# A change to a kernel

A Trainium2 kernel in raw Bass. Each change is traced through the code before it is run; then its result is given, and at the end why.

## The inputs

From the reference program:

~~~python
D_MODEL = 1024
BATCH = 1
SEQ = 256
DEPTH = 2
N_MIXERS = 2
N_LRU_LAYERS = (DEPTH + 1) // 2
N_POOL_LAYERS = DEPTH // 2
D_FF = 11 * D_MODEL // 4
D_RNN = 5 * D_MODEL // 4
LRU_HEADS = 16
LRU_HEAD_DIM = D_RNN // LRU_HEADS
CONV_WIDTH = 4
LRU_C = 8.0
POOL_WINDOWS = (2, 4, 8, 16)
POOL_GROUPS = len(POOL_WINDOWS)
POOL_GROUP_DIM = D_MODEL // POOL_GROUPS
PLE_DIM = 256
RMS_EPS = 1e-6
DA_HEADS = 4
DA_QK_DIM = 64
DA_V_DIM = 2 * DA_QK_DIM
DA_QK_WIDTH = DA_HEADS * 2 * DA_QK_DIM
DA_WIDTH = DA_HEADS * DA_V_DIM
ROPE_THETA = 500000.0
ROT_DIM = DA_QK_DIM // 4
Q_BLOCK = 128
HG_HEADS = 4
HG_K_DIM = 128
HG_V_DIM = 128
HG_K_WIDTH = HG_HEADS * HG_K_DIM
HG_V_WIDTH = HG_HEADS * HG_V_DIM
HG_CHUNK = 64
FFN_HIDDEN = -(-8 * D_MODEL // (3 * 256)) * 256
NORM_EPS = 1e-6
IN_SIZES = (DA_QK_WIDTH, DA_QK_WIDTH, DA_WIDTH,
            HG_K_WIDTH, HG_K_WIDTH, HG_K_WIDTH, HG_V_WIDTH, HG_V_WIDTH,
            D_MODEL, D_MODEL)
IN_WIDTH = sum(IN_SIZES)
def setup_inputs(seed=0):
    out = dict(first_inputs(seed))
    for name, value in second_inputs(seed + 1).items():
        if name != "x":
            out[name + "_2"] = value
    return out
def setup_inputs(seed=0):
    import zlib
    import numpy as np
    out = dict(_drawn_inputs(seed))
    spreads = {}
    factors = {'lru_b_a': 24.319,
     'lru_b_x': 8.0,
     'da_norm_2': 4.692,
     'hg_norm_2': 7.232,
     'ffn_norm_2': 2.906,
     'final_norm_2': 8.271}
    for name, (base, spread) in spreads.items():
        noise = np.random.default_rng([zlib.crc32(name.encode()), seed]).standard_normal(out[name].shape)
        drawn = base * np.exp(spread * noise) if base else spread * noise
        out[name] = __import__('jax').numpy.asarray(drawn.astype(out[name].dtype))
    for name, factor in factors.items():
        out[name] = (out[name] * factor).astype(out[name].dtype)
    return out
~~~

## The kernel

This version passes the check below. Parts that the changes do not touch are left out, as marked.

~~~python
from contextlib import ExitStack
import numpy as np
import concourse.bass as bass
from concourse import mybir
F32 = mybir.dt.float32
F32R = mybir.dt.float32r
I32 = mybir.dt.int32
U8 = mybir.dt.uint8
ALU = mybir.AluOpType
ACT = mybir.ActivationFunctionType
AX_X = mybir.AxisListType.X
P = 128
S = 256
T = S // P
D = 1024
KT = D // P
F = 2816
R = 1280
RT = R // P
# ... lines 20 to 23 left out
FC = 256
CH = F // FC
RAW = 3
RING = 3
AHEAD = 2
HEADS = 4
LEVELS = (128, 64, 32, 16, 8, 4, 2, 1)
POOL_WINDOWS = (2, 4, 8, 16)
ROT = 8
TWO_PI = 6.283185307179586
PI_HI, PI_MID = 6.28125, 0.0019350051879882812
PI_LO = TWO_PI - PI_HI - PI_MID
ROUND = 12582912.0
# ... lines 37 to 42 stand in the diff
L_XB = 2560
L_XC = L_XB + RT * (S + 3) + 2
L_GELU = L_XC + RT * S
L_IG = L_GELU + RT * S
BAND = L_IG + RT * S
POOL_M, POOL_B, POOL_S = 4096, 6144, 7168
Z, Q_B, V_B, A_QK, A_V, G_B, GATE_A, GATE_B = 2048, 4096, 5120, 6144, 8192, 9216, 10240, 12288
# ... lines 50 to 58 left out
def head_pieces():
    out = []
    for head in range(8):
        row = 0
        while row < HD:
# ... lines 64 to 66 left out
            row += n
    return out
def build(nc, a, out):
    ctx = ExitStack()
    def sb(name, shape, dt=F32):
        return ctx.enter_context(nc.sbuf_tensor(name, shape, dt))
    def sem(name):
        return ctx.enter_context(nc.semaphore(name))
    with ctx:
        raw = sb("raw", [P, RAW, BW])
# ... lines 77 to 84 stand in the diff
        gain_col = sb("gain_col", [P, 13, KT])
        ident = sb("ident", [P, P])
        level_mask = sb("level_mask", [P, len(LEVELS), P], U8)
        scr = sb("scr", [P, SCRATCH])
        stat = sb("stat", [P, 132])
        rrow = sb("rrow", [P, S])
        conv_w = sb("conv_w", [P, 4, RT])
        lru_c = sb("lru_c", [P, 4, RT])
        cpos = sb("cpos", [P, 6, RT])
        eps = sb("eps", [P, 2])
# ... lines 95 to 99 left out
        psA = ctx.enter_context(nc.psum_tensor("psA", [P, 4, 512], F32))
        psD = ctx.enter_context(nc.psum_tensor("psD", [P, 4, 512], F32))
        def view(at, *shape):
            n = int(np.prod(shape))
            v = scr[:, at:at + n]
            names = "abcd"[:len(shape)]
            if len(shape) == 1:
                return v
            return v.rearrange(f"p ({' '.join(names)}) -> p {' '.join(names)}", **dict(zip(names[1:], shape[1:])))
        xn = view(XN, T, D)
        tmp_att = view(PROB, T * 512)
        level_words = view(POOL_M, len(LEVELS), P).bitcast(I32)
# ... lines 112 to 117 stand in the diff
        consts_loaded, gain_loaded = sem("consts_loaded"), sem("gain_loaded")
        band_zeroed, band_loaded = sem("band_zeroed"), sem("band_loaded")
        p_loaded, pool_loaded, mix_loaded = sem("p_loaded"), sem("pool_loaded"), sem("mix_loaded")
        ident_loaded, first_gain_loaded, gains_loaded, gains_turned, gains_ready = sem("ident_loaded"), sem("first_gain_loaded"), sem("gains_loaded"), sem("gains_turned"), sem("gains_ready")
        h_ready, ssq_ready, mean_ready, rms_ready = sem("h_ready"), sem("ssq_ready"), sem("mean_ready"), sem("rms_ready")
        hg_ready, turner_ready = sem("hg_ready"), sem("turner_ready")
# ... lines 124 to 129 stand in the diff
        prod_hi_ready, prod_lo_ready = sem("prod_hi_ready"), sem("prod_lo_ready")
        dve_step, act_step = sem("dve_step"), sem("act_step")
        eps_ready, cpos_exp, cpos_ready = sem("eps_ready"), sem("cpos_exp"), sem("cpos_ready")
        xb_ready, xc_ready, gates_done, gates_ready = sem("xb_ready"), sem("xc_ready"), sem("gates_done"), sem("gates_ready")
        tanh_ready, decay_ready, mult_ready = sem("tanh_ready"), sem("decay_ready"), sem("mult_ready")
        gate_in, rows_biased = sem("gate_in"), sem("rows_biased")
        gelu_ready, y_ready, sig_ready = sem("gelu_ready"), sem("y_ready"), sem("sig_ready")
        angles_ready, rope_ready = sem("angles_ready"), sem("rope_ready")
        proj_evac, forget_evac = sem("proj_evac"), sem("forget_evac")
        gap_ready, soft_ready, kk_ready = sem("gap_ready"), sem("soft_ready"), sem("kk_ready")
        lb_in, lb_out = sem("lb_in"), sem("lb_out")
        decay_in, decay_out = sem("decay_in"), sem("decay_out")
        scaled_ready, pair_done, pair_taken = sem("scaled_ready"), sem("pair_done"), sem("pair_taken")
        rec_done, rec_square, rec_sum, rec_rms, rec_ready = sem("rec_done"), sem("rec_square"), sem("rec_sum"), sem("rec_rms"), sem("rec_ready")
        roped, qk_turned, qkT_ready = sem("roped"), sem("qk_turned"), sem("qkT_ready")
        scores_done, max_ready, exp_ready, w_ready = sem("scores_done"), sem("max_ready"), sem("exp_ready"), sem("w_ready")
        w_turned, wT_ready, att_done, att_rows = sem("w_turned"), sem("wT_ready"), sem("att_done"), sem("att_rows")
        att_square, att_sum, att_rms, att_ready = sem("att_square"), sem("att_sum"), sem("att_rms"), sem("att_ready")
        lam_in, lam_exp = sem("lam_in"), sem("lam_exp")
        merged, rows_done = sem("merged"), sem("rows_done")
        stored = sem("stored")
# ... lines 151 to 185 left out
        NP, NL = len(PROJ), len(LEVELS)
# ... lines 187 to 194 left out
        def _(sp):
# ... lines 196 to 198 left out
            def load(n_at, n, src):
                if isinstance(n_at, int):
                    if n_at >= RAW:
                        sp.wait_ge(lo_ready, n_at - RAW + 1)
                else:
                    sp.wait_ge(lo_ready, n_at - (RAW - 1))
                sp.dma_start(dst(n, src), src).then_inc(raw_landed[n % RAW], 16)
            for stage, nxt in zip(plan, plan[1:] + [("end",)]):
                kind = stage[0]
                if kind == "ffn":
# ... lines 209 to 212 left out
                    with sp.Fori(0, (CH - 3) // 2) as j:
                        for e in range(2):
                            up = wg[:, bass.ds((2 * j + (e + 2)) * FC, FC)], wu[:, bass.ds((2 * j + (e + 2)) * FC, FC)]
# ... lines 216 to 249 left out
        def _(pool):
            band = view(BAND, 2, 2, GT, 384)
            pool.memset(scr[:, BAND:BAND + 2 * 2 * GT * 384], 0.0).then_inc(band_zeroed, 1)
            for i, g in enumerate(gains[1:]):
                pool.dma_start(gain_rows[1][i * KT:(i + 1) * KT, :], g.rearrange("(k p) -> k p", p=P)).then_inc(gains_loaded, 16)
# ... lines 255 to 264 left out
            for m, w in enumerate((a["lru_w_a"][0], a["lru_w_x"][0])):
                for head, row, tile, part, cnt in head_pieces():
                    col = head * HD - (tile - 1) * P
                    for g in range(2):
                        pool.dma_start(band[part:part + cnt, m, g, tile, col:col + HD],
                                       w[8 * g + head, row:row + cnt, :]).then_inc(band_loaded, 16)
# ... lines 271 to 273 left out
            for stage, nxt in zip(plan, plan[1:] + [("end",)]):
# ... lines 275 to 285 left out
                if kind == "pool":
# ... lines 287 to 290 left out
                    for t in range(T):
                        pool.tensor_tensor(xn[:, t, :], h[:, t, :], view(POOL_B, D), ALU.add).then_inc(rows_biased, 1)
# ... lines 293 to 299 left out
                if kind == "lru" or kind == "ple" and stage[2] == 0:
                    i = 0 if kind == "lru" else 1
                    pool.wait_ge(h_ready, 2 * T * (updates + 1))
                    pool.dma_start(view(PTOK, T, S), a["p"][i].rearrange("b (t p) d -> p (b t) d", p=P)).then_inc(p_loaded, 16)
                if kind == "lru" or kind == "mix" and stage[1] == 0:
                    l = 0 if kind == "lru" else 1
                    pool.wait_ge(h_ready, 2 * T * (updates + 1))
                    pool.dma_start(view(NRM_DA, 512), a["da_norm_2"][l].rearrange("(o d) -> o d", o=1).broadcast_to([P, 512])).then_inc(mix_loaded, 16)
                    pool.dma_start(view(NRM_HG, 512), a["hg_norm_2"][l].rearrange("(o d) -> o d", o=1).broadcast_to([P, 512])).then_inc(mix_loaded, 16)
                    pool.dma_start(view(LAM, 256), a["da_lambda_2"][l].rearrange("(o i) d -> o (i d)", o=1).broadcast_to([P, 256])).then_inc(mix_loaded, 16)
        def rows_of(ps, t, c, k0=0, k1=4):
            return (ps[:, 0:P * (k1 - k0)].rearrange("p (k s) -> p k s", k=k1 - k0),
                    (slice(4 * c + k0, 4 * c + k1), slice(t * P, (t + 1) * P)))
        norm_pieces = [rows_of(psA[:, 0, :], 0, 0), rows_of(psA[:, 2, :], 1, 0), rows_of(psA[:, 1, :], 0, 1),
                       rows_of(psA[:, 3, :], 1, 1, 0, 2), rows_of(psA[:, 2, :], 1, 1, 2, 4)]
        ple_pieces = [rows_of(psD[:, 2 * t + c, :], t, c) for t, c in BY_COLUMNS]
        merge_pieces = [rows_of(psA[:, 2 * t + c, :], t, c) for t, c in BY_ROWS]
        pool_pieces = [(psA[:, q, :].rearrange("p (k s) -> p k s", k=2), (slice(2 * q, 2 * q + 2), slice(0, S))) for q in range(4)]
        def ple_piece():
            return psA[:, 1, :].rearrange("p (k s) -> p k s", k=2), (slice(8, 10), slice(0, S))
        rec_pieces = [(psD[:, c, :].rearrange("p (k s) -> p k s", k=2), (slice(4 + 2 * c, 6 + 2 * c), slice(0, S))) for c in range(2)]
        att_pieces = [(psA[:, 2 + c, :].rearrange("p (k s) -> p k s", k=2), c) for c in range(2)]
        SSQ, MEAN_A, ROOT, MEAN, INV, STEP, NEG, RSTD, SPARE = 0, 4, 6, 96, 98, 100, 102, 104, 106
        SSQ2, SUM2, ROOT2, V2, INV2, STEP2, RSTD1, FACTOR = 112, 116, 118, 120, 122, 124, 126, 128
# ... lines 324 to 327 left out
        def span(v):
            return v.rearrange("p a b -> p (a b)")
        @block.scalar
        def _(act):
# ... lines 332 to 337 left out
            def split(n_at, n):
                if isinstance(n_at, int):
                    act.wait_ge(raw_landed[n % RAW], 16 * (n // RAW + 1))
                    if n >= RING:
                        act.wait_ge(block_used, n - RING + 1)
                else:
                    act.wait_ge(raw_landed[n % RAW], 32 * n_at + 16 * (n // RAW + 1))
                    act.wait_ge(block_used, 6 * n_at + (n - RING + 1))
                act.activation(hi[:, n % RING, :], raw[:, n % RAW, :], ACT.Copy).then_inc(hi_ready, 1)
            def split_first(c):
                cs = slice(c * BW // 2, (c + 1) * BW // 2)
                act.wait_ge(raw_landed[0], 16)
                act.activation(hi[:, 0, cs], raw[:, 0, cs], ACT.Copy).then_inc((first_hi, hi_ready)[c], 1)
# ... lines 351 to 355 left out
            def split_to(n):
                split_through(n + AHEAD)
# ... lines 358 to 390 left out
            def norm_stats(late=False):
                k = st["norm"]
                st["norm"] = k + 1
                act.activation(col(SPARE), eps[:, 1:2], ACT.Sqrt)
                for t in range(T):
                    for c in range(2):
                        if late:
                            act.wait_ge(h_ready, 2 * T * (st["updates"] - st["renorm"] + 1))
                        else:
                            act.wait_ge(h_ready, 2 * T * st["updates"] + 2 * t + c + 1)
                        act.activation(squares[:, c, :], h[:, t, half_of[c]], ACT.Square, accum_out=col(SSQ + 2 * t + c)).then_inc(ssq_ready, 1)
                        if c == 0:
                            act.wait_ge(ssq_ready, 2 * T * k + 2 * t + 1)
                            act.activation(col(MEAN_A + t), col(SSQ + 2 * t), ACT.Identity, bias=eps[:, 0:1], scale=1.0 / D).then_inc(mean_ready, 1)
                    act.wait_ge(ssq_ready, 2 * T * k + 2 * t + 2)
                    act.wait_ge(mean_ready, T * k + t + 1)
                    act.activation(col(ROOT + t), col(SSQ + 2 * t + 1), ACT.Sqrt, bias=col(MEAN_A + t), scale=1.0 / D).then_inc(rms_ready, 1)
                if late:
                    st["rstd"] += 1
                if late and st["renorm"]:
                    st["renorm"] = 0
                    act.wait_ge(hg_ready, 2 * T)
                    for t, c in BY_ROWS:
                        if (t, c) == (1, 0):
                            act.wait_ge(ssq2_ready, 2)
                        act.activation(squares[:, c, :], xn[:, t, half_of[c]], ACT.Square, accum_out=col(SSQ2 + 2 * t + c)).then_inc(ssq2_ready, 1)
                    act.wait_ge(sum2_ready, 1)
                    act.activation(stat[:, ROOT2:ROOT2 + 2], stat[:, SUM2:SUM2 + 2], ACT.Sqrt, bias=eps[:, 0:1], scale=1.0 / D).then_inc(rms2_ready, 1)
# ... lines 419 to 422 left out
            def constants(part):
                if part == 0:
                    act.wait_ge(cpos_exp, 1)
                    act.activation(cpos[:, 1, :], cpos[:, 0, :], ACT.Exp, scale=-1.0).then_inc(cpos_exp, 1)
                if part == 1:
                    act.wait_ge(angles_ready, 1)
                    act.activation(rope[:, 0, :, :], rope[:, 4, :, :], ACT.Sin).then_inc(rope_ready, 1)
                    act.activation(rope[:, 1, :, :], rope[:, 5, :, :], ACT.Sin).then_inc(rope_ready, 1)
                if part == 2:
                    act.wait_ge(lb_in, 1)
                    act.activation(lbt[:, 4, :, :], lbt[:, 3, :, :], ACT.Exp, scale=-1.0).then_inc(lb_out, 1)
                    act.wait_ge(lb_out, 1)
                    act.activation(lbt[:, 5, :, :], lbt[:, 4, :, :], ACT.Ln, bias=eps[:, 1:2]).then_inc(lb_out, 1)
                    act.activation(lbt[:, 6, :, :], lbt[:, 2, :, :], ACT.Sigmoid, scale=-1.0).then_inc(lb_out, 1)
            for stage, nxt in zip(plan, plan[1:] + [("end",)]):
# ... lines 438 to 443 left out
                if kind == "rescale":
                    norm_stats()
                    st["updates"] += 1
                if kind == "pool":
                    norm_stats()
                    split_through(n + 1)
                    for part in pool_pieces:
                        piece(*part, nth=st["gain"])
                    st["gain"] += 1
                    n += 1
# ... lines 454 to 486 stand in the diff
                    st["ffn"] += 1
                    st["rows"] += 3
                    st["updates"] += 1
                if kind == "lru":
                    half = R // FC
                    gelu = view(L_GELU, RT, S)
                    r, ig, th = view(L_R, RT, S), view(L_IG, RT, S), view(L_XB, RT, S)
                    def recurrent_gates(g):
                        for ft in range(g * GT, (g + 1) * GT):
                            act.wait_ge(gates_done, ft + 1)
                            act.activation(r[:, ft, :], psD[:, ft % 4, 0:S], ACT.Sigmoid, bias=lru_c[:, 1, ft:ft + 1]).then_inc(gates_ready, 1)
                            act.activation(ig[:, ft, :], psD[:, ft % 4, S:2 * S], ACT.Sigmoid, bias=lru_c[:, 2, ft:ft + 1]).then_inc(gates_ready, 1)
# ... lines 499 to 535 left out
                    act.wait_ge(block_used, n)
# ... lines 537 to 545 left out
                if kind == "ple":
# ... lines 547 to 554 left out
                    def gate(t, c, n=n, rows_=st["rows"], rstd=st["rstd"]):
                        act.wait_ge(rstd_ready, rstd)
                        if (t, c) == (1, 1):
                            act.wait_ge(block_used, n)
                        else:
                            act.wait_ge(rows_done, rows_ - 3 + 2 * c + t + 1)
                        act.activation(view(SIG, T, D)[:, t, half_of[c]], psD[:, 2 * t + c, :], ACT.Sigmoid, scale=col(RSTD + t)).then_inc(sig_ready, 1)
                    st["gate"] = gate
                    st["updates"] += 1
                if kind == "mix":
# ... lines 565 to 593 left out
                    def take(i):
                        act.wait_ge(pair_done, (NL + 1) * l + i + 2)
                        act.activation(near if i < 0 else cross, pairs, ACT.Copy).then_inc(pair_taken, 1)
                    def exponentials(u):
# ... lines 598 to 601 left out
                        for e in range(4):
                            ps = psA[:, 2 + e // 2, (e % 2) * S:(e % 2 + 1) * S]
                            act.activation(prob[:, e, :], ps, ACT.Exp, bias=stat[:, 48 + e:49 + e], scale=0.125,
                                           accum_out=stat[:, 56 + e:57 + e]).then_inc(exp_ready, 1)
                    def weights_turned(u):
                        act.wait_ge(w_turned, UNITS * l + u + 1)
                        act.activation(view(W_T, 512), psD[:, 2, :], ACT.Copy).then_inc(wT_ready, 1)
                    def rows_out(u):
                        act.wait_ge(att_done, UNITS * l + u + 1)
                        act.activation(view(ATT, T, 512)[:, u // 2, (u % 2) * S:(u % 2 + 1) * S], psD[:, 3, 0:S], ACT.Copy).then_inc(att_rows, 1)
                    for i, (c, first) in enumerate(PROJ):
# ... lines 613 to 617 left out
                        if i in (10, 11):
                            e = i - 10
                            act.wait_ge(qk_turned, 2 * l + e + 1)
                            act.activation(view(QK_T + 1024 * e, 1024), span(psA[:, 2:4, :]), ACT.Copy).then_inc(qkT_ready, 1)
# ... lines 622 to 642 left out
                        if i >= QUERY:
                            act.wait_ge(rstd_ready, st["rstd"])
                            act.wait_ge(block_used, n)
                            j = c - first
                            ps = psA[:, proj_bank(i), :].rearrange("p (f s) -> p f s", f=2)
# ... lines 648 to 670 left out
                    act.activation(tmp2[:, 0:T * 512], span(psD[:, 0:2, :]), ACT.Square).then_inc(rec_square, 1)
# ... lines 672 to 688 left out
        def _(dve):
# ... lines 690 to 695 left out
            def split(n_at, n):
                dve.wait_ge(hi_ready, n_at if n_at is not None else n + 1)
                dve.tensor_tensor(lo[:, n % RING, :], raw[:, n % RAW, :], hi[:, n % RING, :].bitcast(F32), ALU.subtract).then_inc(lo_ready, 1)
# ... lines 699 to 702 left out
            def split_to(n):
                split_through(n + AHEAD)
# ... lines 705 to 777 left out
            def norm_stats(factor=None, row=True):
                for t in range(T):
                    root(t)
                if st["renorm"]:
                    st["renorm"] = 0
                    two = lambda c: stat[:, c:c + 2]
                    step(dve.tensor_copy(two(RSTD1), two(RSTD)))
                    dve.wait_ge(ssq2_ready, 2 * T)
                    pairs = stat[:, SSQ2:SSQ2 + 2 * T].rearrange("p (t c) -> p t c", c=2)
                    step(dve.tensor_reduce(two(SUM2), pairs, AX_X, ALU.add))
                    settle()
                    step(dve.tensor_tensor(two(SUM2), two(SUM2), two(RSTD), ALU.mult))
                    settle()
                    step(dve.tensor_tensor(two(SUM2), two(SUM2), two(RSTD), ALU.mult))
                    settle()
                    dve.memset(stat[:, 14:15], 0.0).then_inc(sum2_ready, 1)
                    for t, c in BY_ROWS:
                        dve.tensor_scalar(h[:, t, half_of[c]], xn[:, t, half_of[c]], col(RSTD1 + t), None, ALU.mult).then_inc(h_ready, 1)
                    dve.wait_ge(rms2_ready, 1)
                    inverse_root(D, 2, SUM2, ROOT2, V2, INV2, STEP2)
                    step(dve.tensor_tensor(two(RSTD), two(RSTD), two(INV2), ALU.mult))
                    settle()
                if factor is not None:
                    step(dve.tensor_scalar(stat[:, FACTOR:FACTOR + 2], stat[:, RSTD:RSTD + 2], factor, None, ALU.mult))
                    settle()
                dve.memset(stat[:, 15:16], 0.0).then_inc(rstd_ready, 1)
                if row:
                    for t in range(T):
                        diagonal_of(t).then_inc(turner_ready, 1)
            def take_row():
                st["row"] = st.get("row", 0) + 1
                dve.wait_ge(row_done, st["row"])
                dve.tensor_copy(rrow[:], psD[:, 0, 0:S]).then_inc(row_ready, 1)
                dve.wait_ge(row_ready, st["row"])
            def take_gains(i):
                cols = span(gain_col[:, gain_cols[i], :])
                dve.wait_ge(gains_turned, i + 1)
                dve.tensor_copy(cols, psD[:, 3, 0:cols.shape[1]]).then_inc(gains_ready, 1)
                dve.wait_ge(gains_ready, i + 1)
                if i:
                    dve.tensor_tensor(gain_col[:, RENORM, :], gain_col[:, RENORM, :], gain_col[:, len(gains) - 1, :], ALU.mult).then_inc(gains_ready, 1)
                    dve.wait_ge(gains_ready, 3)
            def by_row(ps):
                return ps.rearrange("p (f s) -> p f s", s=S), rrow[:].unsqueeze(1).broadcast_to([P, 2, S])
# ... lines 822 to 839 left out
            def head_sums(squares_, square_ready, nth, sum_ready):
                dve.wait_ge(square_ready, nth)
                dve.tensor_reduce(stat[:, 16:24], squares_.rearrange("p (e v) -> p e v", v=P), AX_X, ALU.add).then_inc(sum_ready, 1)
# ... lines 843 to 855 left out
            def constants(part):
# ... lines 857 to 926 left out
            for stage, nxt in zip(plan, plan[1:] + [("end",)]):
# ... lines 928 to 952 left out
                if kind == "pool":
# ... lines 954 to 965 left out
                    def pooled(t, c, n=n):
                        summed(t, c, n, True)
                        y = view(POOL_M, T, D)[:, t, half_of[c]]
                        step(dve.tensor_tensor(y, psD[:, 2 * t + c, :], view(POOL_S, D)[:, half_of[c]], ALU.mult))
                        settle()
                        dve.wait_ge(rows_biased, t + 2)
                        return dve.tensor_tensor(h[:, t, half_of[c]], xn[:, t, half_of[c]], y, ALU.add)
# ... lines 973 to 1020 stand in the diff
                    def fed_forward(t, c, n=n, columns=by_columns(nxt)):
                        summed(t, c, n, columns)
                        return dve.scalar_tensor_tensor(h[:, t, half_of[c]], psD[:, 2 * t + c, :], col(FACTOR + t), h[:, t, half_of[c]], ALU.mult, ALU.add)
                    st["update"], st["early"] = fed_forward, 3
                    st["ffn"] += 1
                    st["updates"] += 1
                if kind == "lru":
                    half = R // FC
                    xb, xc = view(L_XB, RT, S + 3), view(L_XC, RT, S)
                    r, ig, th = view(L_R, RT, S), view(L_IG, RT, S), view(L_XB, RT, S)
# ... lines 1031 to 1033 left out
                    def evacuate(i):
                        dve.wait_ge(block_used, n + 1)
                        ps, row = by_row(psA[:, i % 4, :])
                        if i < half:
                            dve.tensor_tensor(xb[:, 2 * i:2 * i + 2, 3:S + 3], ps, row, ALU.mult).then_inc(xb_ready, 1)
                        else:
                            i2 = 2 * (i - half)
                            dve.tensor_tensor(gelu[:, i2:i2 + 2, :], ps, row, ALU.mult).then_inc(gate_in, 1)
# ... lines 1042 to 1126 left out
                if kind == "mix":
# ... lines 1128 to 1134 left out
                    def take_forget(i):
                        dve.wait_ge(block_used, n)
                        ds = slice(512 * i, 512 * (i + 1))
                        ps, row = by_row(psA[:, proj_bank(i), :])
                        dve.tensor_tensor(z2[:, ds].rearrange("p (f s) -> p f s", s=S), ps, row, ALU.mult).then_inc(forget_evac, 1)
                        dve.wait_ge(forget_evac, 2 * FORGET * l + 2 * i + 1)
                        dve.scalar_tensor_tensor(tmp2[:, ds], z2[:, ds], -1.0, z2[:, ds], ALU.mult, ALU.max).then_inc(forget_evac, 1)
                    def take_query(i):
                        dve.wait_ge(block_used, n)
                        ps, row = by_row(psA[:, proj_bank(i), :])
                        dve.tensor_tensor(view(Q_B + 512 * (i - FORGET), 2, S), ps, row, ALU.mult).then_inc(query_evac, 1)
# ... lines 1146 to 1168 left out
                    def diagonal():
                        dve.wait_ge(kk_ready, 2 * l + 2)
                        settle()
                        dve.tensor_tensor(view(K_SUM, HS), kk2[:, 0:HS], kk2[:, HS:2 * HS], ALU.add).then_inc(scaled_ready, 1)
# ... lines 1173 to 1203 left out
                    def rotate(e):
# ... lines 1205 to 1216 left out
                        dve.tensor_tensor(x2, w, y, ALU.add).then_inc(roped, 1)
# ... lines 1218 to 1240 left out
                    def attention_weights(u):
# ... lines 1242 to 1251 left out
                        for hh in range(2):
                            dve.scalar_tensor_tensor(w_att[:, hh, :], prob[:, 2 + hh, :], stat[:, 72 + hh:73 + hh], w_att[:, hh, :],
                                                     ALU.mult, ALU.add).then_inc(w_ready, 1)
# ... lines 1255 to 1318 left out
                    dve.scalar_tensor_tensor(rec, view(G_B, T * 512), 1.0, rec, ALU.add, ALU.mult).then_inc(rec_ready, 1)
# ... lines 1320 to 1325 left out
                    dve.wait_ge(block_used, n - 2)
# ... lines 1327 to 1329 left out
                    for t in range(T):
                        for c in range(2):
# ... lines 1332 to 1334 left out
                            dve.tensor_tensor(mrg[:, t, half_of[c]], mrg[:, t, half_of[c]], gb[:, t, half_of[c]], ALU.add).then_inc(merged, 1)
# ... lines 1336 to 1353 left out
        def _(pe):
            st = {"norm": 0, "piece": 0, "ffn": 0, "updates": 0, "row": 0, "turns": None}
            def features(n_at, n, to, fresh=False):
                if n == 0:
                    pe.wait_ge(first_lo, 1)
                else:
                    pe.wait_ge(lo_ready, n_at)
                w_hi = hi[:, n % RING, :].rearrange("p (k f) -> p k f", f=FC)
                w_lo = lo[:, n % RING, :].rearrange("p (k f) -> p k f", f=FC)
                for k0, k1 in [(0, 4), (4, 6), (6, 8)] if fresh else [(0, KT)]:
                    if fresh:
                        xT_pieces(1 if k0 == 6 else 2)
                    if n == 0 and k0 == KT // 2:
                        pe.wait_ge(lo_ready, 1)
                    for f in range(2):
                        if fresh and k0 == 0 and f == 1:
                            st["turns"](3)
                        fs = slice(f * P, (f + 1) * P)
                        for k in range(k0, k1):
                            for e, (w, x) in enumerate(((w_hi, xTh), (w_hi, xTl), (w_lo, xTh))):
# ... lines 1374 to 1379 stand in the diff
                w_hi = hi[:, n % RING, :].rearrange("p (k f) -> p k f", f=FC)
                w_lo = lo[:, n % RING, :].rearrange("p (k f) -> p k f", f=FC)
                for t in range(T):
                    ts = slice(t * P, (t + 1) * P)
                    for k in range(KT):
                        for e, (x, w) in enumerate(((xTh, w_hi), (xTh, w_lo), (xTl, w_hi))):
                            last = pe.matmul(to[:, t * FC:(t + 1) * FC], x[:, k, ts], w[:, k, :], start=(k == 0 and e == 0),
                                             stop=(k == KT - 1 and e == 2))
                last.then_inc(block_used, 1)
            def share(n, x_hi, x_lo, to, t, cs, first, final):
                w_hi = hi[:, n % RING, :].rearrange("p (k f) -> p k f", f=D)
                w_lo = lo[:, n % RING, :].rearrange("p (k f) -> p k f", f=D)
# ... lines 1392 to 1398 left out
            def contract(n_at, n, x_hi, x_lo, to, first=False, final=False):
                pe.wait_ge(lo_ready, n_at)
                for t in range(T):
                    last = share(n, x_hi, x_lo, to, t, (0, 1), first, final)
                last.then_inc(block_used, 1)
            def contract_last(n, x, y, to, first=False, y_ready_at=None, nxt=None):
                pe.wait_ge(lo_ready, n + 1)
                if nxt and by_columns(nxt):
# ... lines 1407 to 1409 left out
                    pe.wait_ge(lo_ready, n + 2)
# ... lines 1411 to 1415 left out
                    share(n, *x, to, 1, (1,), first, False).then_inc(block_used, 1)
                    st["turns"](1)
                    share(n + 1, *y, to, 0, (1,), False, True).then_inc(rows_done, 1)
                    share(n + 1, *y, to, 1, (1,), False, True).then_inc(block_used, 1)
# ... lines 1420 to 1423 left out
                pe.wait_ge(lo_ready, n + 2)
# ... lines 1425 to 1428 left out
                share(n, *x, to, 1, (1,), first, False).then_inc(block_used, 1)
                share(n + 1, *y, to, 1, (1,), False, True).then_inc(block_used, 1)
            def xT_rows(k):
                return xTh[:, k:k + 2], xTl[:, k:k + 2]
            def xT_pieces(k):
                st["piece"] += k
                pe.wait_ge(xT_ready, st["piece"])
            def turn(to, rows_, k, t):
                return pe.transpose(to, rows_[:, t, k * P:(k + 1) * P], ident[:])
            def turns_of(nxt, ready):
                parts = ple_pieces if nxt[0] == "ple" else norm_pieces
                def turns(i):
# ... lines 1441 to 1452 left out
            def turn_gains(i):
# ... lines 1454 to 1458 left out
                pe.transpose(psD[:, 3, 0:rows_in.shape[0]], rows_in, ident[0:rows_in.shape[0], 0:rows_in.shape[0]]).then_inc(gains_turned, 1)
            pe.wait_ge(ident_loaded, 16)
            n = 0
            for stage, nxt in zip(plan, plan[1:] + [("end",)]):
# ... lines 1463 to 1468 left out
                if kind == "pool":
# ... lines 1470 to 1480 left out
                    pe.wait_ge(lo_ready, n + 1)
                    w_hi, w_lo = (v[:, n % RING, :].rearrange("p (k f) -> p k f", f=FC) for v in (hi, lo))
                    st["turns"] = turns_of(nxt, 2 * T * (st["updates"] + 1))
                    for t, c in BY_COLUMNS:
# ... lines 1485 to 1492 left out
                        last.then_inc(block_used if (t, c) == (1, 1) else rows_done, 1)
                        if (t, c) == (0, 1):
                            st["turns"](0)
                    st["turns"](1)
                    st["turns"](2)
                    n += 1
                if kind == "ffn":
                    c0 = st["ffn"] * CH
# ... lines 1501 to 1527 stand in the diff
                                last = turn(psA[:, 1, k * S + t * P:k * S + (t + 1) * P], view(PTOK, T, S), k, t)
                        last.then_inc(turned, 1)
                    x, y = ((prod_hi[:, c % 2], prod_lo[:, c % 2]) for c in (CH - 2, CH - 1))
                    contract_last(n + 2, x, y, psD, y_ready_at=c0 + CH, nxt=nxt)
                    n += 4
                    st["ffn"] += 1
                if kind == "lru":
                    half = R // FC
                    band, xc = view(BAND, 2, 2, GT, 384), view(L_XC, RT, S)
# ... lines 1537 to 1570 left out
                if kind == "ple":
                    xT_pieces(1)
                    pe.wait_ge(lo_ready, n + 1)
                    share(n, *xT_rows(KT), psA, 0, (0, 1), True, True)
                    st["turns"](3)
                    share(n, *xT_rows(KT), psA, 1, (0, 1), True, True).then_inc(block_used, 1)
# ... lines 1577 to 1585 left out
                if kind == "mix":
# ... lines 1587 to 1591 left out
                    def pair(i):
                        k0 = (NL + 1) * l
                        pe.wait_ge(scaled_ready, k0 + i + 2)
                        if i < 0:
                            pe.wait_ge(query_evac, 2 * l + 2)
                        if i >= 0:
                            pe.wait_ge(pair_taken, k0 + i + 1)
                        q, k_ = (q_b, view(K_SUM, HEADS, S)) if i < 0 else (tmp2[:, 0], tmp2[:, 1])
                        ps = psD[:, 0:2, :].rearrange("p b (e s) -> p (b e) s", s=P)
# ... lines 1601 to 1689 left out
                    pe.wait_ge(lo_ready, n + 1)
# ... lines 1691 to 1697 left out
                    share(n, prod_hi[:, 1], prod_lo[:, 1], psA, 1, (0, 1), False, True).then_inc(block_used, 1)
# ... lines 1699 to 1711 left out
                    pe.wait_ge(lo_ready, n + 1)
# ... lines 1713 to 1715 left out
                    share(n, *xT_rows(0), psD, 1, (0, 1), True, False).then_inc(block_used, 1)
# ... lines 1717 to 1758 left out
~~~

## The check

Each version is built for the chip and then run in the instruction-level simulator with its race detector on. The run must end, and the outputs must be finite and agree with the reference within bounds. A version can fail by a data race, a semaphore race, a deadlock, NaN or inf, wrong values, a read of memory that it has not written, or a refusal by the build. The simulator fills memory that was never written with NaN and refuses most reads of bytes that still belong to an earlier tile.

## Change 1, to the kernel above

~~~diff
--- before.py
+++ after.py
@@ -37,6 +37,7 @@
 LAM_INIT = [0.8 - 0.6 * float(np.exp(-0.3 * l)) for l in range(2)]
 XN = 0
 SIL, PROD = 2048, 3072
+GATE_L, UP_L, UP = 0, 512, 1024
 SIG = 2048
 PTOK = 8192
 L_R = 0
@@ -77,8 +78,8 @@
         hi = sb("hi", [P, RING, BW], F32R)
         lo = sb("lo", [P, RING, BW], F32R)
         h = sb("h", [P, T, D])
-        xTh = sb("xTh", [P, RT, S], F32R)
-        xTl = sb("xTl", [P, RT, S], F32R)
+        xT = sb("xT", [P, RT, 2, S], F32R)
+        xTh, xTl = xT[:, :, 0, :], xT[:, :, 1, :]
         prod_hi = sb("prod_hi", [P, 2, 2, S], F32R)
         prod_lo = sb("prod_lo", [P, 2, 2, S], F32R)
         gain = sb("gain", [P, D])
@@ -112,6 +113,7 @@
         turner = view(TURNER, T, P)
         squares = view(SQUARES, 512).bitcast(mybir.dt.bfloat16).rearrange("p (c d) -> p c d", c=2)
         sil, prod = view(SIL, 2, 2 * S), view(PROD, 2, 2 * S)
+        gate_l, up_l, up = view(GATE_L, 2, S), view(UP_L, 2, S), view(UP, 2, 2, S)
         raw_landed = [sem(f"raw_landed{i}") for i in range(RAW)]
         hi_ready, lo_ready, block_used = sem("hi_ready"), sem("lo_ready"), sem("block_used")
         x_loaded = [sem(f"x_loaded{t}") for t in range(T)]
@@ -124,6 +126,7 @@
         rstd_ready, row_done, row_ready, z_ready = sem("rstd_ready"), sem("row_done"), sem("row_ready"), sem("z_ready")
         ssq2_ready, sum2_ready, rms2_ready = sem("ssq2_ready"), sem("sum2_ready"), sem("rms2_ready")
         query_evac = sem("query_evac")
+        gate_l_ready, up_l_ready, gate_summed, up_summed = sem("gate_l_ready"), sem("up_l_ready"), sem("gate_summed"), sem("up_summed")
         first_hi, first_lo = sem("first_hi"), sem("first_lo")
         turned, xTh_ready, xT_ready = sem("turned"), sem("xTh_ready"), sem("xT_ready")
         silu_ready, prod_ready = sem("silu_ready"), sem("prod_ready")
@@ -454,33 +457,60 @@
                     st["rows"] += 3
                     st["updates"] += 1
                 if kind == "ffn":
-                    def gated(c_at, c):
+                    def gate_half(used):
+                        act.wait_ge(block_used, used)
+                        act.activation(gate_l, psA[:, 0:2, S:2 * S], ACT.Copy).then_inc(gate_l_ready, 1)
+                    def up_half(used):
+                        act.wait_ge(block_used, used)
+                        act.activation(up_l, psA[:, 2:4, S:2 * S], ACT.Copy).then_inc(up_l_ready, 1)
+                    def silu(c_at, c):
                         act.wait_ge(z_ready, c_at + 1)
                         act.activation(sil[:, c % 2, :], sil[:, c % 2, :], ACT.Silu).then_inc(silu_ready, 1)
+                    def prod_high(c_at, c):
                         act.wait_ge(prod_ready, c_at + 1)
                         act.activation(span(prod_hi[:, c % 2]), prod[:, c % 2, :], ACT.Copy).then_inc(prod_hi_ready, 1)
                     c0 = st["ffn"] * CH
-                    for b in range(5):
-                        split_to(n)
-                        if b == 0:
-                            norm_stats(late=True)
-                        if b in (1, 3):
-                            gated(c0 + b // 2, b // 2)
-                        if b == 4 and st["ffn"] < 3:
-                            constants(st["ffn"])
-                        n += 1
+                    split_to(n)
+                    gate_half(n + 1)
+                    norm_stats(late=True)
+                    n += 1
+                    up_half(n + 1)
+                    split_to(n)
+                    n += 1
+                    split_to(n)
+                    gate_half(n + 1)
+                    silu(c0, 0)
+                    prod_high(c0, 0)
+                    n += 1
+                    split_to(n)
+                    up_half(n + 1)
+                    silu(c0 + 1, 1)
+                    prod_high(c0 + 1, 1)
+                    n += 1
+                    split_to(n)
+                    if st["ffn"] < 3:
+                        constants(st["ffn"])
+                    n += 1
                     with act.Fori(0, (CH - 3) // 2) as j:
                         for b in range(6):
                             split(j, n + b + AHEAD)
+                            if b % 3 == 0:
+                                gate_half(6 * j + (n + b + 1))
+                                silu(2 * j + (c0 + 2 + b // 3), b // 3)
                             if b % 3 == 1:
-                                gated(2 * j + (c0 + 2 + b // 3), b // 3)
+                                up_half(6 * j + (n + b + 1))
+                                prod_high(2 * j + (c0 + 2 + b // 3), b // 3)
                     n += 3 * (CH - 3)
                     st["split"] += 3 * (CH - 3)
                     for b in range(4):
                         if b < 3:
                             split_to(n)
+                        if b == 0:
+                            gate_half(n + 1)
+                            silu(c0 + CH - 1, CH - 1)
                         if b == 1:
-                            gated(c0 + CH - 1, CH - 1)
+                            up_half(n + 1)
+                            prod_high(c0 + CH - 1, CH - 1)
                         if b == 2 and nxt[0] == "ple":
                             piece(*ple_piece())
                         n += 1
@@ -973,48 +1003,68 @@
                     st["update"], st["early"] = pooled, 3
                     st["updates"] += 1
                 if kind == "ffn":
-                    def scaled_gate(c, used):
-                        dve.wait_ge(block_used, used)
-                        ps, row = by_row(psA[:, c % 2, :])
-                        dve.tensor_tensor(sil[:, c % 2, :].rearrange("p (f s) -> p f s", s=S), ps, row, ALU.mult).then_inc(z_ready, 1)
+                    both = lambda v: v.rearrange("p (f s) -> p f s", s=S)
+                    def gate_sum(c_at, c):
+                        dve.wait_ge(gate_l_ready, c_at + 1)
+                        dve.tensor_tensor(both(sil[:, c % 2, :]), psA[:, 0:2, 0:S], gate_l, ALU.add).then_inc(gate_summed, 1)
+                    def scaled_gate(c_at, c):
+                        dve.wait_ge(gate_summed, c_at + 1)
+                        v, row = by_row(sil[:, c % 2, :])
+                        dve.tensor_tensor(v, v, row, ALU.mult).then_inc(z_ready, 1)
+                    def up_sum(c_at, c):
+                        dve.wait_ge(up_l_ready, c_at + 1)
+                        dve.tensor_tensor(up[:, c % 2], psA[:, 2:4, 0:S], up_l, ALU.add).then_inc(up_summed, 1)
                     def gated(c_at, c):
-                        dve.wait_ge(silu_ready, c_at)
-                        dve.tensor_tensor(prod[:, c % 2, :], sil[:, c % 2, :], psA[:, 2 + c % 2, :], ALU.mult).then_inc(prod_ready, 1)
-                        dve.wait_ge(prod_hi_ready, c_at)
+                        dve.wait_ge(silu_ready, c_at + 1)
+                        dve.wait_ge(up_summed, c_at + 1)
+                        dve.tensor_tensor(prod[:, c % 2, :], sil[:, c % 2, :], span(up[:, c % 2]), ALU.mult).then_inc(prod_ready, 1)
+                        dve.wait_ge(prod_hi_ready, c_at + 1)
                         dve.tensor_tensor(span(prod_lo[:, c % 2]), prod[:, c % 2, :], span(prod_hi[:, c % 2]).bitcast(F32), ALU.subtract).then_inc(prod_lo_ready, 1)
                     c0 = st["ffn"] * CH
-                    for b in range(5):
-                        split_to(n)
-                        if b == 0:
-                            norm_stats(factor=stage[4])
-                        if b == 1:
-                            take_row()
-                            if st["ffn"] == 0:
-                                take_gains(1)
-                        if b in (1, 3):
-                            scaled_gate(b // 2, n)
-                            dve.wait_ge(block_used, n + 1)
-                            gated(c0 + b // 2 + 1, b // 2)
-                        if b == 4 and st["ffn"] < 3:
-                            constants(st["ffn"])
-                        n += 1
+                    split_to(n)
+                    gate_sum(c0, 0)
+                    norm_stats(factor=stage[4])
+                    n += 1
+                    up_sum(c0, 0)
+                    split_to(n)
+                    n += 1
+                    split_to(n)
+                    take_row()
+                    if st["ffn"] == 0:
+                        take_gains(1)
+                    scaled_gate(c0, 0)
+                    gate_sum(c0 + 1, 1)
+                    gated(c0, 0)
+                    n += 1
+                    scaled_gate(c0 + 1, 1)
+                    split_to(n)
+                    up_sum(c0 + 1, 1)
+                    gated(c0 + 1, 1)
+                    n += 1
+                    split_to(n)
+                    if st["ffn"] < 3:
+                        constants(st["ffn"])
+                    n += 1
                     with dve.Fori(0, (CH - 3) // 2) as j:
                         for b in range(6):
                             split(6 * j + (n + b + AHEAD + 1), n + b + AHEAD)
                             if b % 3 == 0:
-                                scaled_gate(b // 3, 6 * j + (n + b + 1))
+                                gate_sum(2 * j + (c0 + 2 + b // 3), b // 3)
+                                scaled_gate(2 * j + (c0 + 2 + b // 3), b // 3)
                             if b % 3 == 1:
-                                dve.wait_ge(block_used, 6 * j + (n + b + 1))
-                                gated(2 * j + (c0 + 3 + b // 3), b // 3)
+                                up_sum(2 * j + (c0 + 2 + b // 3), b // 3)
+                                gated(2 * j + (c0 + 2 + b // 3), b // 3)
                     n += 3 * (CH - 3)
                     st["split"] += 3 * (CH - 3)
                     for b in range(4):
                         if b < 3:
                             split_to(n)
+                        if b == 0:
+                            gate_sum(c0 + CH - 1, CH - 1)
+                            scaled_gate(c0 + CH - 1, CH - 1)
                         if b == 1:
-                            scaled_gate(CH - 1, n)
-                            dve.wait_ge(block_used, n + 1)
-                            gated(c0 + CH, CH - 1)
+                            up_sum(c0 + CH - 1, CH - 1)
+                            gated(c0 + CH - 1, CH - 1)
                         if b == 2 and nxt[0] == "ple":
                             piece(*ple_piece())
                         n += 1
@@ -1374,6 +1424,36 @@
                                 last = pe.matmul(to[:, f * S:(f + 1) * S], w[:, k, fs], x[:, k, :],
                                                  start=(k == 0 and e == 0 and not (fresh and f)),
                                                  stop=(k == KT - 1 and e == 2 and not (fresh and f == 0)))
+                last.then_inc(block_used, 1)
+            def feature_pairs(n_at, n, bank, fresh=False):
+                w_hi = hi[:, n % RING, :].rearrange("p (k f) -> p k f", f=FC)
+                w_lo = lo[:, n % RING, :].rearrange("p (k f) -> p k f", f=FC)
+                def high(f, k0, k1):
+                    for k in range(k0, k1):
+                        pe.matmul(psA[:, bank + f, :], w_hi[:, k, f * P:(f + 1) * P], xT[:, k].rearrange("p e s -> p (e s)"),
+                                  start=(k == 0), stop=False)
+                def low(f, k0, k1):
+                    for k in range(k0, k1):
+                        last = pe.matmul(psA[:, bank + f, 0:S], w_lo[:, k, f * P:(f + 1) * P], xTh[:, k, :],
+                                         start=False, stop=(k == KT - 1))
+                    return last
+                for k0, k1 in [(0, 4), (4, 6), (6, 8)] if fresh else [(0, KT)]:
+                    if fresh:
+                        xT_pieces(1 if k0 == 6 else 2)
+                    if n:
+                        pe.wait_ge(hi_ready, n_at)
+                    else:
+                        pe.wait_ge(hi_ready if k0 else first_hi, 1)
+                    high(0, k0, k1)
+                    if fresh and k0 == 0:
+                        st["turns"](3)
+                    high(1, k0, k1)
+                    if n:
+                        pe.wait_ge(lo_ready, n_at)
+                    else:
+                        pe.wait_ge(lo_ready if k0 else first_lo, 1)
+                    low(0, k0, k1)
+                    last = low(1, k0, k1)
                 last.then_inc(block_used, 1)
             def tokens(n_at, n, to):
                 pe.wait_ge(lo_ready, n_at)
@@ -1501,27 +1581,32 @@
                     def down(n_at, n, c_at, c, first=False):
                         pe.wait_ge(prod_lo_ready, c_at)
                         contract(n_at, n, prod_hi[:, c % 2], prod_lo[:, c % 2], psD, first)
-                    features(n + 1, n, psA[:, 0, :], fresh=True)
-                    features(n + 2, n + 1, psA[:, 2, :])
+                    def gates(n_at, n, c_at, fresh=False):
+                        pe.wait_ge(gate_summed, c_at)
+                        feature_pairs(n_at, n, 0, fresh)
+                    def ups(n_at, n, c_at):
+                        pe.wait_ge(up_summed, c_at)
+                        feature_pairs(n_at, n, 2)
+                    feature_pairs(n + 1, n, 0, fresh=True)
+                    feature_pairs(n + 2, n + 1, 2)
+                    gates(n + 3, n + 2, c0 + 1)
                     row_of_scales()
                     if st["ffn"] == 0:
                         turn_gains(1)
-                    features(n + 3, n + 2, psA[:, 1, :])
-                    features(n + 4, n + 3, psA[:, 3, :])
+                    ups(n + 4, n + 3, c0 + 1)
                     down(n + 5, n + 4, c0 + 1, 0, first=True)
                     n += 5
                     with pe.Fori(0, (CH - 3) // 2) as j:
                         for e in range(2):
-                            pe.wait_ge(prod_ready, 2 * j + (c0 + e + 1))
-                            features(6 * j + (n + 3 * e + 1), n + 3 * e, psA[:, e, :])
-                            features(6 * j + (n + 3 * e + 2), n + 3 * e + 1, psA[:, 2 + e, :])
+                            gates(6 * j + (n + 3 * e + 1), n + 3 * e, 2 * j + (c0 + e + 2))
+                            ups(6 * j + (n + 3 * e + 2), n + 3 * e + 1, 2 * j + (c0 + e + 2))
                             down(6 * j + (n + 3 * e + 3), n + 3 * e + 2, 2 * j + (c0 + e + 2), 1 + e)
                     n += 3 * (CH - 3)
-                    pe.wait_ge(prod_ready, c0 + CH - 2)
-                    features(n + 1, n, psA[:, 0, :])
-                    features(n + 2, n + 1, psA[:, 2, :])
+                    gates(n + 1, n, c0 + CH - 1)
+                    ups(n + 2, n + 1, c0 + CH - 1)
                     pe.wait_ge(prod_lo_ready, c0 + CH - 1)
                     if nxt[0] == "ple":
+                        pe.wait_ge(gate_summed, c0 + CH)
                         pe.wait_ge(p_loaded, 16 * (nxt[2] + 1))
                         for t in range(T):
                             for k in range(2):
~~~

### Trace

1. Hunks in order.
- Constants GATE_L=0, UP_L=512, UP=1024, all in `scr`.
- `xTh`/`xTl` become the two halves of one `xT [P, RT, 2, S]`.
- Views `gate_l` 0..512, `up_l` 512..1024 and `up` 1024..2048.
- Four new semaphores: gate_l_ready, up_l_ready, gate_summed, up_summed.
- ACT ffn: copies of columns S:2S of psA banks 0,1 and 2,3, with silu and prod_high split apart.
- DVE ffn: sums the PSUM half with the copied half, then scales.
- PE: `feature_pairs` writes bank and bank+1. The gate pair uses banks 0,1 and the up pair uses banks 2,3.
- PE ffn: gates/ups wait on the sums, `row_of_scales` moves after the third block, and a gate_summed wait is added before the ple turns.

2. Operands. `xT[:, k]` flattened is 512 contiguous elements, so the moving operand is 512 wide and the output is one full 2 KiB bank. `psA[:, 0:2, S:2*S]` is [P,2,256], matching `gate_l`. Each DVE sum has one PSUM input and one SBUF input, which stays within the single PSUM tensor input that the Trainium skill allows on VectorE. The xT total is RT*2*S, as before. Arithmetic: `high` puts w_hi·x_hi in columns 0:S and w_hi·x_lo in S:2S; `low` adds w_lo·x_hi to 0:S. The sum holds the same three products as before.

3. Accumulation flags. `high` has start at k=0 for each bank, and f=0 and f=1 are in different banks, so neither clears the other. `low` uses start=False on columns already written. Columns S:2S never see stop=True. The skill's PSUM page says last_mm has no observable effect, and the old fresh path also read f=0 columns that had no stop. The values are right.

4. Steady loop, j=0, e=0. `gates(n+1, n, c0+2)` waits gate_summed c0+2, which is sums 0 and 1. Each sum first waits gate_l_ready, so both readers of banks 0,1 are finished. ACT then waits block_used n+1 and copies. DVE waits gate_l_ready c0+3 and sums into sil slot 0. The previous reader of slot 0 was gated(c0, 0), earlier on DVE, which after that read waits prod_hi_ready, and ACT's prod_high had waited its prod_ready. At e=1 the target is c0+3, the sum of chunk 2. At the last trip j=3, e=1 it is c0+9, and the tail waits c0+CH-1 = c0+10. The up side has the same counts. ACT and DVE never read one bank together, because DVE waits for the ACT copy.

5. Could this hang? PE block 2 (gates, c0+1) needs gate_sum(c0,0), which DVE runs before norm_stats. That sum needs gate_half(n+1) on ACT, which needs only block 0. ACT up_half(base+2) precedes the split of base+3. PE blocks 0 and 1 need only hi/lo up to base+1, already split. DVE up_sum(c0,0) waits ACT up_half, which follows ACT norm_stats, whose inputs come earlier. take_row needs row_of_scales, which follows block 2. Block 2 needs lo of base+2, split at DVE block 0. No cycle is found.

6. hi waits. PE now reads hi after hi_ready n_at with n_at = n+1, which is that block's ACT copy. ACT rewrites the slot only after block_used, incremented by the last matmul. The low part waits lo_ready. Ordered.

7. Scratch 0..2048 is `xn`. PE transposes from xn precede the end of the fresh block on PE, so `gate_half` after block_used is behind them. If renorm were set in an ffn stage, ACT norm_stats and DVE's `h = xn * RSTD1` would read xn after gate_l overwrote its first 512 columns. Where renorm is set is left out. The second model's first stage after the final norm appears to be mix, so this stays a side risk. At the end of a stage, the next h update follows gated on DVE, so `up` is free.

8. Fresh block and the banks of the transposed input. `norm_pieces` places piece 0 (t0,c0) in bank 0, piece 1 (t1,c0) in bank 2, piece 2 (t0,c1) in bank 1, piece 3 (t1,c1,k0:2) in bank 3 and piece 4 (k2:4) in bank 2. `features(fresh)` wrote only bank 0 here. Now `feature_pairs(n + 1, n, 0, fresh=True)` writes banks 0 and 1. First group k 0..4: `xT_pieces(2)` waits for two evacuations, pieces 0 and 1. high(0,0,4) writes bank 0, whose piece 0 is out. After `turns(3)`, `high(1,0,4)` writes bank 1 with start=True. Has piece 2 left bank 1?

9. The counts say it has not been awaited. The next `xT_pieces(2)`, for k 4..6, is the wait covering pieces 2 and 3, and it stands after high(1,0,4) and low(1,0,4). The hi_ready and lo_ready waits of this first group concern weights that are split before piece 2 is evacuated. Matmul order on PE says only that the transposes of piece 2 are done, not that ACT and DVE have read them.

10. Could `turns(3)` supply the order? Its body is left out. It turns (t1,c1), so it needs that input. The h update for (1,1) waits for the last contraction. In the printed pool stage, `turns(1)` and `turns(2)` are issued after that contraction's block_used, so DVE can make (1,1) before piece 2 is even transposed. A wait on that input therefore need not cover the evacuation of piece 2. Only an unseen wait that covers it, such as one on xT_ready at 3, would do so, and the old placement (piece 1 awaited, bank 1 untouched) had no need of it.

11. Consequence: PE writes bank 1 while ACT or DVE may read piece 2. The skill names this a bank collision, and the new start matmul can also replace the transposed data before it is read. It recurs at every ffn stage entered through norm_pieces.

12. Remaining places. Block 1 writes banks 2,3 after all five pieces were awaited. For ple, bank 1 is guarded by `pe.wait_ge(gate_summed, c0 + CH)`. The row in psD bank 0 is taken before prod_lo allows `down`.

13. Weighing: the ring, the sums and the flags close. The unclosed access is high(1,0,4) on bank 1 against the evacuation of piece 2. A race report is the likeliest first failure, with wrong values behind it. The left-out body of `turns` and the place of renorm leave some room.

Verdict before the run: it fails with a data race (chance of passing: 27 in 100).

### Result

The version failed with a data race.

~~~text
PsumBankConflict: PSUM bank conflict (core 0): Activation READ(psA) and the earlier PE WRITE(psA) both use PSUM bank 1, partitions 0-31, and nothing orders them: the earlier instruction is PE instruction #32 and engine Activation is only synchronized with PE instructions through #13.
Prior Instruction I-5469 :  PE Matmult out=[dt.float32@psA_set+512:[[2048, 128], [1, 256]]] in=[dt.float32r@xT_set+1024:[[5120, 128], [1, 256]], dt.float32r@lo_set+640:[[6144, 128], [1, 128]]] start_tensor_calc=False stop_tensor_calc=False tile_size=(128, 128) tile_position=(0, 0) 
Current Instruction I-862 : ACT Activation wait:S[gains_ready]>=1 out=[dt.float32r@xT_set+2048:[[5120, 128], [1, 128]]] in=[dt.float32@psA_set+512:[[2048, 128], [1, 128]], 0, dt.float32@gain_col_set+4:[[104, 128], [1, 1]], 0] func=ActivationFunctionType.Copy 
~~~

## Trying a fix

Steps 8, 9 and 11 found it: PE #32 is `low(1, 0, 4)` at k=2 (`lo_set+640`) writing bank 1; Activation, synchronized through PE #13, still reads piece 2 there into `xT_set+2048`. Bank 1 must wait for the second `xT_pieces(2)`; bank 0 need not.

~~~diff
--- before.py
+++ after.py
@@ -1445,8 +1445,11 @@
                     else:
                         pe.wait_ge(hi_ready if k0 else first_hi, 1)
+                    first_group = fresh and k0 == 0
+                    m0 = 0 if k0 == 4 else k0
                     high(0, k0, k1)
-                    if fresh and k0 == 0:
+                    if first_group:
                         st["turns"](3)
-                    high(1, k0, k1)
+                    else:
+                        high(1, m0, k1)
                     if n:
                         pe.wait_ge(lo_ready, n_at)
@@ -1454,5 +1457,6 @@
                         pe.wait_ge(lo_ready if k0 else first_lo, 1)
                     low(0, k0, k1)
-                    last = low(1, k0, k1)
+                    if not first_group:
+                        last = low(1, m0, k1)
                 last.then_inc(block_used, 1)
             def tokens(n_at, n, to):
~~~

Bank 1 is first written after `xT_pieces(2)` has covered pieces 2 and 3, and `turns(3)` still precedes that wait, so no cycle arises. The second group runs k 0 to 6 for f=1, which keeps the single start and every product. No count changes. The remaining risk is a fault that the early stop hid: scratch reused at left-out addresses, renorm reading `xn`, or psA columns never marked stop. The printed orders otherwise close. Chance of passing: 74 in 100.

The patched version passed the check.

The run confirms that holding f=1 back until the second `xT_pieces(2)` closes the conflict, and that the early stop had hidden no further fault that the check finds; the patched version was not run on a chip. The patch cures the fault. It gives up the overlap of `high(1, 0, 4)` and `low(1, 0, 4)` with the evacuation of pieces 2 and 3, though bank 1 needs only piece 2. That wait could instead stand right after `st["turns"](3)`, holding `low(0, 0, 4)` too.

## Why change 1 failed

The PSUM page of the Trainium skill decides the case: two engines that touch one bank and quadrant need an order between them, even at different addresses. An overlap there gives `PSUM_COLLISION` and wrong reads on a chip; this was not run on one. Here the columns are the same as well, so a matmul that lands before the read replaces the transposed data of piece 2. Before the change, `features(n + 1, n, psA[:, 0, :], fresh=True)` kept both halves in bank 0, whose piece the first `xT_pieces(2)` had already covered.

The trace in hindsight. Steps 8 and 9 decided it and hold. Step 13 singled out `high(1, 0, 4)`; the message prints a matmul of `low(1, 0, 4)`, which step 9 had listed under the same missing wait. Step 10 rested on the left-out body of `turns`; the message settles that no wait there gives the order. Step 7's doubt about renorm and `xn` rested on left-out lines and a guess that the stage is mix; the patched version keeps GATE_L at 0 and passes the check, so no such fault shows there.

To carry over. When a matmul block comes to write another PSUM bank while earlier results may still be waiting there for their readers, list each bank whose readers have not been awaited against every bank that the early matmuls write.
